# A change to a kernel

A Trainium2 kernel in raw Bass. Each change is traced through the code before it is run; then its result is given, and at the end why.

## The inputs

From the reference program:

~~~python
D_MODEL = 1024
BATCH = 1
SEQ = 256
DEPTH = 1
MLSTM_HEADS = 4
MLSTM_WIDTH = D_MODEL
MLSTM_HEAD_DIM = MLSTM_WIDTH // MLSTM_HEADS
MLSTM_CHUNK = 64
CONV_WIDTH = 4
ATTN_PATTERNS = ((128, 1), (512, 4), (2048, 16))
ATTN_GROUP_HEADS = 4
ATTN_HEAD_DIM = 128
ATTN_HEADS = ATTN_GROUP_HEADS * len(ATTN_PATTERNS)
ATTN_WIDTH = ATTN_HEADS * ATTN_HEAD_DIM
ATTN_OUT_WIDTH = ATTN_GROUP_HEADS * ATTN_HEAD_DIM
ATTN_BLOCK = 128
ALIBI_MAX_BIAS = 8.0
N_EXPERTS = 16
N_EXPERT_GROUPS = 4
EXPERTS_PER_GROUP = N_EXPERTS // N_EXPERT_GROUPS
TOP_K = 2
D_FF_EXPERT = 512
IN_SPLITS = (MLSTM_WIDTH, MLSTM_WIDTH, MLSTM_WIDTH, MLSTM_WIDTH, 2 * MLSTM_HEADS,
             ATTN_WIDTH, ATTN_WIDTH, ATTN_WIDTH, D_MODEL, D_MODEL)
IN_COLS = sum(IN_SPLITS)
EPS = 1e-6
kernel_name = "hybrid_mlstm_dilated_alibi_moe_block"
_drawn_inputs = setup_inputs
def setup_inputs(seed: int = 0) -> dict:
    key = jax.random.key(seed)
    ks = jax.random.split(key, 24)
    nrm = lambda k, shape, s: jax.random.normal(k, shape, jnp.float32) * s
    D, H = D_MODEL, MLSTM_HEADS
    i_b = nrm(ks[5], (DEPTH, H), 0.1)
    f_b = jnp.linspace(3.0, 6.0, H, dtype=jnp.float32)[None, :] + nrm(ks[6], (DEPTH, H), 0.1)
    return {
        "x": nrm(ks[0], (BATCH, SEQ, D), 1.0),
        "c": nrm(ks[1], (BATCH, D), 1.0),
        "ada_w": nrm(ks[2], (DEPTH, D, 6 * D), 0.5 * D ** -0.5),
        "ada_b": nrm(ks[3], (DEPTH, 6 * D), 0.02),
        "w_in": nrm(ks[4], (DEPTH, D, IN_COLS), D ** -0.5),
        "mlstm_conv": nrm(ks[7], (DEPTH, CONV_WIDTH, 2 * MLSTM_WIDTH), CONV_WIDTH ** -0.5),
        "mlstm_gate_b": jnp.concatenate([i_b, f_b], axis=-1),
        "mlstm_norm_g": 1.0 + nrm(ks[8], (DEPTH, MLSTM_WIDTH), 0.02),
        "w_branch_m": nrm(ks[9], (DEPTH, MLSTM_WIDTH, D), MLSTM_WIDTH ** -0.5),
        "w_branch_a": nrm(ks[10], (DEPTH, ATTN_OUT_WIDTH, D), ATTN_OUT_WIDTH ** -0.5),
        "w_out": nrm(ks[11], (DEPTH, D, D), D ** -0.5),
        "router_w": nrm(ks[12], (D, N_EXPERTS), D ** -0.5),
        "router_b": nrm(ks[13], (N_EXPERTS,), 0.01),
        "w_gate_e": nrm(ks[14], (DEPTH, N_EXPERTS, D, D_FF_EXPERT), D ** -0.5),
        "w_up_e": nrm(ks[15], (DEPTH, N_EXPERTS, D, D_FF_EXPERT), D ** -0.5),
        "w_down_e": nrm(ks[16], (DEPTH, N_EXPERTS, D_FF_EXPERT, D), D_FF_EXPERT ** -0.5),
        "norm_mix_g": 1.0 + nrm(ks[17], (DEPTH, D), 0.02),
        "norm_ffn_g": 1.0 + nrm(ks[18], (DEPTH, D), 0.02),
        "final_norm_g": 1.0 + nrm(ks[19], (D,), 0.02),
    }
def setup_inputs(seed=0):
    import zlib
    import numpy as np
    out = dict(_drawn_inputs(seed))
    spreads = {}
    factors = {'mlstm_norm_g': 8.0, 'norm_mix_g': 5.663, 'norm_ffn_g': 2.811, 'final_norm_g': 2.838}
    for name, (base, spread) in spreads.items():
        noise = np.random.default_rng([zlib.crc32(name.encode()), seed]).standard_normal(out[name].shape)
        drawn = base * np.exp(spread * noise) if base else spread * noise
        out[name] = __import__('jax').numpy.asarray(drawn.astype(out[name].dtype))
    for name, factor in factors.items():
        out[name] = (out[name] * factor).astype(out[name].dtype)
    return out
~~~

## The kernel

This version passes the check below. Parts that the changes do not touch are left out, as marked.

~~~python
import math
from contextlib import ExitStack
import concourse.bass as bass
from concourse import mybir
ALU = mybir.AluOpType
ACT = mybir.ActivationFunctionType
F32 = mybir.dt.float32
F32R = mybir.dt.float32r
I32 = mybir.dt.int32
AX_X = mybir.AxisListType.X
P = 128
D = 1024
KT = D // P
T = 256
TT = T // P
NB = 512
KB = 4
EPS = 1e-6
NEG = -1e30
MH, MD = 4, 256
AH, AD, AG = 12, 128, 3
AM = AH // AG
PATTERNS = ((128, 1), (512, 4), (2048, 16))
NE, FF = 16, 512
GROUPS, PER = 4, 4
SLOTS = 64
VISITS = T // SLOTS
RAW, RING = 4, 3
IF_AT = 4 * D
IF_N = 2 * MH
IN_GROUPS = (
    [("qk", c, True) for c in range(0, 2 * D, NB)]
    + [("vm", c, False) for c in range(2 * D, 3 * D, NB)]
    + [("qa", c, True) for c in range(IF_AT + IF_N, IF_AT + IF_N + 1536, NB)]
    + [("ka", c, True) for c in range(IF_AT + IF_N + 1536, IF_AT + IF_N + 3072, NB)]
    + [("va", c, False) for c in range(IF_AT + IF_N + 3072, IF_AT + IF_N + 4608, NB)]
    + [("o", c, False) for c in range(3 * D, 4 * D, NB)]
    + [("gm", c, True) for c in range(IF_AT + IF_N + 4608, IF_AT + IF_N + 4608 + D, NB)]
    + [("ga", c, True) for c in range(IF_AT + IF_N + 4608 + D, IF_AT + IF_N + 4608 + 2 * D, NB)]
)
GROUP_LIST = IN_GROUPS + [("bm", 0, True), ("bm", NB, True), ("ba", 0, True), ("ba", NB, True),
                          ("wo", 0, False), ("wo", NB, False)]
EARLY = 3
BLOCKS = [(_g, _h * KB, _h == 0, _h == 1) for _h in range(2) for _g in range(EARLY)]
for _g, (_kind, _c, _cm) in list(enumerate(GROUP_LIST))[EARLY:]:
    _halves = 1 if _kind == "ba" else 2
    for _h in range(_halves):
        BLOCKS.append((_g, _h * KB, _h == 0, _h == _halves - 1))
LAST_BLOCK = {g: b for b, (g, _, _, end) in enumerate(BLOCKS) if end}
NBLK = len(BLOCKS)
# ... lines 51 to 56 stand in the diff
M_SCALE_AT = 22
MASKS_AT = 24
SCORE_A_AT = [28, 31, 34, 37]
TURN_A_AT = [30, 33, 36, 39]
VALUE_A_AT = [31, 34, 37, 40]
M_OUT_AT = 35
M_TURN_AT = [BLK_IN - 2, BLK_IN - 1]
FFN_COL_AT, SHIFT_LOGIT_AT = (42, 43), 44
# ... lines 65 to 75 stand in the diff
    if _s in ADA_AT:
        STREAM.append(("ada", ADA_AT[_s]))
POS = {item: n for n, item in enumerate(STREAM)}
QUADS = NE // 4
PAIRS = NE // 2
RSLOTS = 16
PARTS = [(matrix, half) for matrix in ("gate", "up", "down") for half in range(2)]
NPART = len(PARTS)
def build(nc, A, out):
    with ExitStack() as ctx:
# ... lines 86 to 88 left out
        def at(name, kib, shape, dt=F32):
            return nc.alloc_sbuf_tensor_at(name, shape, dt, offset=base + int(kib * K))
# ... lines 91 to 99 left out
        def sem(name):
            return ctx.enter_context(nc.semaphore(name))
        raw = [at(f"raw{i}", 8 * i, [P, KB, NB]) for i in range(RAW)]
        hi = [at(f"hi{i}", 32 + 8 * i, [P, KB, NB], F32R) for i in range(RING)]
        lo = [at(f"lo{i}", 56 + 8 * i, [P, KB, NB], F32R) for i in range(RING)]
        u_hi = at("u_hi", 80, [P, KT, T], F32R)
        u_lo = at("u_lo", 88, [P, KT, T], F32R)
        hm_hi = at("hm_hi", 80, [P, KT, T], F32R)
        hm_lo = at("hm_lo", 88, [P, KT, T], F32R)
        qk_m = at("qk_m", 96, [P, 2 * KT, T])
        v_m = at("v_m", 112, [P, TT, D])
# ... lines 111 to 117 stand in the diff
        k_a = at("k_a", 132, [P, AH, T])
        v_a = at("v_a", 144, [P, TT, AH * AD])
        y_hi = at("y_hi", 120, [P, KT, T], F32R)
        y_lo = at("y_lo", 128, [P, KT, T], F32R)
        x_in = at("x_in", 156, [P, TT, D])
        prob = at("prob", 156, [P, 1152])
        ha_hi = at("ha_hi", 156, [P, AM, T], F32R)
        ha_lo = at("ha_lo", 160, [P, AM, T], F32R)
        h_m = at("h_m", 164, [P, TT, D])
        x_res = at("x_res", 164, [P, TT, D])
        mod = at("mod", 172, [P, 4, D])
        ha_f32 = at("ha_f32", 188, [P, AM, T])
        ring = [at(f"ring{i}", k, [P, KB * FF]) for i, k in enumerate(
            (80, 88, 140, 148, 104, 112, 0, 8, 16, 24, 40, 64, 48, 72, 32, 56))]
        scratch = at("scratch", 96, [P, TT, D])
        xg_lo = at("xg_lo", 96, [P, TT, D], F32R)
        x_hat = at("x_hat", 120, [P, TT, D])
        xe_t = at("xe_t", 120, [P, KT, 4 * SLOTS])
        x_res_t = [at("x_res_t0", 160, [P, KB, T]), at("x_res_t1", 128, [P, KB, T])]
        xg_hi = at("xg_hi", 128, [P, TT, D], F32R)
        result = at("result", 128, [P, TT, D])
# ... lines 139 to 141 left out
        rt = at("rt", 156, [P, 16, TT, NE])
# ... lines 143 to 153 left out
        ident = small("ident", [P, P])
        ones = small("ones", [P, P])
# ... lines 156 to 167 left out
        vec = small("vec", [P, 104])
        rows = turned[:, 1, 0:P]
        cs = small("cs", [P, KT])
        st = small("st", [P, 40])
        chan = small("chan", [P, 3, KT])
        w_if = small("w_if", [P, KT, IF_N])
        wif = small("wif", [P, KT, 2 * IF_N], F32R)
        gate_b = small("gate_b", [P, IF_N])
# ... lines 176 to 179 left out
        rw = small("rw", [P, KT, NE])
        rb = small("rb", [P, NE])
        ffn_col = small("ffn_col", [P, 2, KT])
        logit_shift = small("logit_shift", [P, NE])
        w_pair = small("w_pair", [P, TT, 2])
        w_slot = small("w_slot", [P, 2])
        many = small("many", [P, 2])
        many_i = small("many_i", [P, 2], I32)
        ps = [ctx.enter_context(nc.psum_tensor(f"ps{i}", [P, 512], F32)) for i in range(8)]
# ... lines 189 to 195 stand in the diff
        pool_step, act_step, dve_step = sem("pool_step"), sem("act_step"), sem("dve_step")
        pe_side, act_side, dve_side = sem("pe_side"), sem("act_side"), sem("dve_side")
        qk_ready = sem("qk_ready")
        x_again, fin_loaded = sem("x_again"), sem("fin_loaded")
        ring_loaded = [sem(f"ring_loaded{i}") for i in range(RSLOTS)]
        group_used = sem("group_used")
        lo_split = sem("lo_split")
        onehot_ready, slots_turned, gathered, xe_act, xe_dve, scat_ready, scattered = (sem(n) for n in (
            "onehot_ready", "slots_turned", "gathered", "xe_act", "xe_dve", "scat_ready", "scattered"))
        sg_ready, he_ready, he_turned, he_t_ready, y_out, y_hi_ready, y_split = (sem(n) for n in (
            "sg_ready", "he_ready", "he_turned", "he_t_ready", "y_out", "y_hi_ready", "y_split"))
        moe_done, out_ready, stored = (sem(n) for n in ("moe_done", "out_ready", "stored"))
# ... lines 208 to 223 stand in the diff
                    pe.append("gates"); dve.append("gate_abs"); act += ["gate_exp", "gate_ln"]
                    dve += ["gate_1p", "lf"]
                if s == MASKS_AT:
                    dve.append("masks")
                if s == CUMSUM_AT:
                    pe.append("cumsum"); dve.append("neg_g")
                if s == GATE_T_AT:
                    pe.append("gate_t"); dve.append("run_min")
                if s == GATE_BACK_AT:
                    pe.append("gate_back"); dve.append("m_neg"); act.append("floor")
                if s in SCORE_M_AT:
                    h = SCORE_M_AT.index(s)
                    pe.append(f"m_score{h}"); dve.append(f"m_log{h}"); act.append(f"m_exp{h}"); dve.append(f"m_p{h}")
                if s in VALUE_M_AT:
                    h = VALUE_M_AT.index(s)
                    pe.append(f"m_val{h}"); act.append(f"m_num{h}")
                if s == M_SCALE_AT:
                    dve.append("m_var"); act.append("m_sqrt"); dve.append("m_scale")
                if s in TURN_A_AT:
                    h = TURN_A_AT.index(s)
                    pe.append(f"a_turn{h}"); act.append(f"a_turned{h}")
                if s in VALUE_A_AT:
                    h = VALUE_A_AT.index(s)
                    pe.append(f"a_val{h}"); act.append(f"a_out{h}")
                if s in SCORE_A_AT:
                    h = SCORE_A_AT.index(s)
# ... lines 250 to 280 left out
        def after(eng, *events):
            for e in events:
                engine, count = where[e]
                eng.wait_ge(side_sem[engine], count)
        def event(ins, name):
            engine, count = where[name]
            made[engine] += 1
            assert made[engine] == count, (name, made[engine], count)
            ins.then_inc(side_sem[engine], 1)
        def stepper(eng, s):
            count = [0]
            def step(ins):
                count[0] += 1
                ins.then_inc(s, 1)
                eng.wait_ge(s, count[0])
# ... lines 296 to 299 left out
        def banks_of(g):
            n = g if g < EARLY else (g - EARLY) % 2
            return 2 * n, 2 * n + 1
        def evacuated(eng, g):
# ... lines 304 to 307 left out
            eng.wait_ge(evac_dve if e == "dve" else evac_act, groups.index(g) + 1)
        def raw_here(eng, item):
            n = POS[item]
            eng.wait_ge(raw_loaded[n % RAW], 16 * (n // RAW + 1))
            return raw[n % RAW]
        def used_up(eng, item):
# ... lines 314 to 330 stand in the diff
            return A[w][0].rearrange("(k p) n -> p k n", p=P)[:, k0:k0 + KB, c:c + NB]
        def hm_bank(h, k):
            return ps[(0, 1, 4, 5)[2 * h + k // 2]][:, (k % 2) * T:(k % 2 + 1) * T]
        m_i, m_f, m_abs, m_lf, m_cum, m_ng, m_g, m_floor, m_den, m_ss, m_rec, m_tmp = range(12)
        block = ctx.enter_context(nc.Block())
        @block.sync
# ... lines 337 to 347 stand in the diff
                if item == ("w", BLK_IN + 4):
                    after(sp, "hm_t1")
                    sp.dma_start(x_res[:], A["x"][0].rearrange("(t p) n -> p t n", p=P)).then_inc(x_again, 16)
            matrices = {"gate": A["w_gate_e"][0], "up": A["w_up_e"][0], "down": A["w_down_e"][0]}
            def load(slot, p, part, e):
                matrix, half = PARTS[part]
                w = matrices[matrix][(2 * p + e) % NE].rearrange("(k p) n -> p k n", p=P)
                k = w.shape[1] // 2
                sp.dma_start(ring[slot][:].rearrange("p (k n) -> p k n", k=k), w[:, half * k:(half + 1) * k, :]
# ... lines 357 to 360 left out
            sp.wait_ge(block_done, BLK_IN + 4)
            load_group(0)
            load_group(1)
            after(sp, "y_lo1")
            load_group(2)
            used_up(sp, STREAM[-1])
            load_group(3)
            load_group(4)
            for g in range(5, 8):
                sp.wait_ge(block_done, NBLK - 7 + g)
                load_group(g)
            after(sp, "x1_1_t1")
            sp.dma_start(fin_g[:], A["final_norm_g"].rearrange("(a n) -> a n", a=1).broadcast_to([P, D])).then_inc(fin_loaded, 16)
            for g in range(RSLOTS // 2, PAIRS * NPART):
                sp.wait_ge(group_used, g - RSLOTS // 2 + 1)
# ... lines 376 to 378 left out
            with sp.If(again == 1):
                with sp.Fori(0, VISITS - 1) as v:
                    for p in range(PAIRS):
                        sp.wait_ge(group_used, PAIRS * NPART * v + (PAIRS * NPART + p * NPART))
# ... lines 383 to 385 left out
            for t in range(TT):
                sp.wait_ge(out_ready, t + 1)
                sp.dma_start(out[0, t * P:(t + 1) * P, :], result[:, t, :]).then_inc(stored, 16)
            sp.wait_ge(stored, 16 * TT)
        @block.gpsimd
        def _(pool):
            step = stepper(pool, pool_step)
            step(nc.gpsimd.memset(ones[:], 1.0))
            step(nc.gpsimd.memset(neg_tri[:], 0.0))
            nc.gpsimd.affine_select(out=ident[:], in_=neg_tri[:], compare_op=ALU.not_equal, fill=1.0, base=0,
                                    pattern=[[-1, P]], channel_multiplier=1).then_inc(consts_ready, 1)
            nc.gpsimd.affine_select(out=tri_le[:], in_=ones[:], compare_op=ALU.is_ge, fill=0.0, base=0,
# ... lines 398 to 402 left out
            nc.gpsimd.memset(mod[:], 0.0).then_inc(acc_zero, 1)
# ... lines 404 to 406 left out
            nc.gpsimd.affine_select(out=tri_lt, in_=ones[:], compare_op=ALU.is_ge, fill=0.0, base=-1,
                                    pattern=[[1, P]], channel_multiplier=-1).then_inc(consts_ready, 1)
            for t in range(TT):
                after(pool, f"x_hat{t}")
                nc.gpsimd.tensor_tensor(xg_lo[:, t, :], x_hat[:, t, :], xg_hi[:, t, :].bitcast(F32), ALU.subtract
                                        ).then_inc(lo_split, 1)
        @block.scalar
        def _(act):
            A_ = nc.scalar.activation
# ... lines 416 to 421 stand in the diff
            act.dma_start(rows[0:64, :], A["mlstm_conv"][0].rearrange("j (c p) -> (j c) p", p=P)).then_inc(rows_loaded, 16)
            act.dma_start(rows[64:72, :], A["norm_mix_g"][0].rearrange("(c p) -> c p", p=P)).then_inc(rows_loaded, 16)
            act.dma_start(rows[72:80, :], A["mlstm_norm_g"][0].rearrange("(c p) -> c p", p=P)).then_inc(rows_loaded, 16)
            act.dma_start(rows[80:96, :], A["ada_b"][0, 0:2 * D].rearrange("(c p) -> c p", p=P)).then_inc(rows_loaded, 16)
            act.dma_start(rows[96:104, :], A["norm_ffn_g"][0].rearrange("(c p) -> c p", p=P)).then_inc(rows_loaded, 16)
            act.wait_ge(c_loaded, 16)
            event(A_(cs[:], cs[:], ACT.Silu), "c_silu")
            act.wait_ge(x_loaded, 16)
            step(A_(h_m[:, 0, :], x_in[:, 0, :], ACT.Square, accum_out=st[:, 0:1]))
# ... lines 431 to 440 stand in the diff
            event(ins, "x_up")
            def u_split_hi(j):
                after(act, "x_up", f"chan{j}")
                for k in range(KB * j, KB * (j + 1)):
                    ins = A_(u_hi[:, k, :], x_t[:, k, :], ACT.Identity, scale=chan[:, 2, k:k + 1], bias=chan[:, 0, k:k + 1])
                event(ins, f"u_hi{j}")
            split_hi(0)
            u_split_hi(0)
            split_hi(1)
            for s in range(NBLK):
                if s + AHEAD < NBLK:
# ... lines 452 to 457 stand in the diff
                    gq, half = CONV_AT[s]
                    act.wait_ge(block_done, LAST_BLOCK[gq] + 1)
                    for c in range(2 * half, 2 * half + 2):
                        ins = A_(qk_m[:, 4 * gq + c, :], ps[banks_of(gq)[half]][:, (c % 2) * T:(c % 2 + 1) * T], ACT.Copy,
                                 scale=vec[:, 3 * 16 + 4 * gq + c:3 * 16 + 4 * gq + c + 1])
                    event(ins, f"conv{s}")
                if s - 1 in CONV_AT and CONV_AT[s - 1][1] == 1:
                    gq = CONV_AT[s - 1][0]
                    evacuated(act, gq)
                    A_(qk_m[:, 4 * gq:4 * gq + 4, :], qk_m[:, 4 * gq:4 * gq + 4, :], ACT.Silu).then_inc(qk_ready, 1)
                g, _, _, end = BLOCKS[s]
                kind, _, _ = GROUP_LIST[g]
                if end and evac_engine(g) == "act":
                    act.wait_ge(block_done, s + 1)
                    first = min(x for x, (n, _, _) in enumerate(GROUP_LIST) if n == kind)
                    j = g - first
                    banks = banks_of(g)
                    func = ACT.Sigmoid if kind in ("o", "gm", "ga") else ACT.Copy
                    if kind == "o" and j == 0:
                        after(act, "m_val3")
                    if kind == "gm" and j == 0:
                        after(act, "m_val3")
                    if kind == "qa" and j == 0:
                        after(act, "u_lo1")
                    dst = {"vm": v_m, "va": v_a, "o": sig_o, "qa": q_a, "ka": k_a, "gm": sig_gm, "ga": sig_ga}[kind]
                    for n, bank in enumerate(banks):
                        if kind in ("vm", "va", "o"):
                            view, src = dst[:, n, j * NB:(j + 1) * NB], ps[bank][:]
                        else:
                            view = dst[:, 4 * j + 2 * n:4 * j + 2 * n + 2, :]
                            src = ps[bank][:].rearrange("p (c t) -> p c t", c=2)
# ... lines 489 to 575 left out
            def fill_xe(kb, cols, bank):
                for kk in (2 * kb, 2 * kb + 1):
                    ins = A_(xe_t[:, kk, 0:cols], ps[bank][:, (kk % 2) * T:(kk % 2) * T + cols], ACT.Identity,
                             scale=ffn_col[:, 1, kk:kk + 1], bias=ffn_col[:, 0, kk:kk + 1])
                ins.then_inc(xe_act, 1)
            def gate_silu(n):
                act.wait_ge(group_used, n * NPART + 2)
                A_(sg[:], ps[4][:], ACT.Silu).then_inc(sg_ready, 1)
# ... lines 584 to 603 left out
            with act.If(again == 1):
                with act.Fori(0, (VISITS - 1) * PAIRS) as i:
# ... lines 606 to 611 left out
                    A_(sg[:], ps[4][:], ACT.Silu).then_inc(sg_ready, 1)
# ... lines 613 to 618 left out
            A_(st[:, 31:32], st[:, 2:3], ACT.Sqrt)
            for t in range(TT):
                act.wait_ge(moe_done, t + 1)
                for h in range(2):
                    ins = A_(squares[:], ps[2 * t + h][:], ACT.Square, scale=1.0 / 32.0,
                             accum_out=st[:, 16 + 2 * t + h:17 + 2 * t + h])
# ... lines 625 to 627 left out
                after(act, f"x2_var{t}")
                event(A_(st[:, 32 + t:33 + t], st[:, 20 + t:21 + t], ACT.Sqrt), f"x2_sqrt{t}")
        @block.vector
        def _(dve):
            V = nc.vector
            step = stepper(dve, dve_step)
# ... lines 634 to 679 stand in the diff
                event(V.scalar_tensor_tensor(out=chan[:, 2, half], in0=chan[:, 1, half], scalar=1.0,
                                             in1=vec[:, 64 + KB * j:68 + KB * j], op0=ALU.add, op1=ALU.mult), f"chan{j}")
                after(dve, "x_up", f"chan{j}")
                for k in range(KB * j, KB * (j + 1)):
# ... lines 684 to 703 stand in the diff
                if s == 0:
                    ada(6)
                    ada(7)
                    split_lo(EARLY)
# ... lines 708 to 713 stand in the diff
                if s in CONV_AT:
                    gq, half = CONV_AT[s]
                    after(dve, f"conv{s}")
                    for back in (1, 2, 3):
                        for c in range(2 * half, 2 * half + 2):
                            tap = (3 - back) * 16 + 4 * gq + c
                            src = ps[banks_of(gq)[half]][:, (c % 2) * T:(c % 2 + 1) * T]
                            dst = qk_m[:, 4 * gq + c, back:T]
                            ins = V.scalar_tensor_tensor(out=dst, in0=src[:, 0:T - back], scalar=vec[:, tap:tap + 1],
                                                         in1=dst, op0=ALU.mult, op1=ALU.add)
# ... lines 724 to 728 left out
                kind, col, _ = GROUP_LIST[g]
                banks = banks_of(g)
                if end and kind in ("bm", "ba", "wo") and s < NBLK - 1:
                    dve.wait_ge(block_done, s + 1)
                if end and kind == "bm":
                    j = col // NB
                    for n, bank in enumerate(banks):
                        view = sig_gm[:, 4 * j + 2 * n:4 * j + 2 * n + 2, :]
                        ins = V.tensor_tensor(view, ps[bank][:].rearrange("p (c t) -> p c t", c=2), view, ALU.mult)
# ... lines 738 to 849 left out
                if s in SCORE_A_AT:
# ... lines 851 to 854 left out
                    for n in range(AG):
# ... lines 856 to 861 left out
                        src = ps[5][:, n * T:(n + 1) * T] if n < 2 else ps[6][:, 0:T]
# ... lines 863 to 878 left out
                if s in M_TURN_AT:
                    h = M_TURN_AT.index(s)
                    after(dve, f"hm_hi{h}")
                    for k in range(KB):
                        kk = KB * h + k
# ... lines 884 to 985 left out
            def split_y():
                V.tensor_tensor(y_lo_e[:], y_e[:], y_hi_e[:].bitcast(F32), ALU.subtract).then_inc(y_split, 1)
# ... lines 988 to 1049 left out
            for t in range(TT):
                after(dve, f"x2_ss{t}")
                event(V.tensor_scalar(st[:, 20 + t:21 + t], st[:, 16 + 2 * t:17 + 2 * t], st[:, 17 + 2 * t:18 + 2 * t], EPS,
                                      ALU.add, ALU.add), f"x2_var{t}")
                after(dve, f"x2_sqrt{t}")
                step(V.reciprocal(st[:, 34 + t:35 + t], st[:, 32 + t:33 + t]))
                for h in range(2):
                    ins = V.scalar_tensor_tensor(out=result[:, t, h * NB:(h + 1) * NB], in0=ps[2 * t + h][:],
                                                 scalar=st[:, 34 + t:35 + t], in1=fin_g[:, h * NB:(h + 1) * NB],
                                                 op0=ALU.mult, op1=ALU.mult)
                ins.then_inc(out_ready, 1)
        @block.tensor
# ... lines 1062 to 1100 stand in the diff
                    evacuated(pe, g - EARLY if g < EARLY + 2 else g - 2)
                if g == 21:
                    after(pe, f"hm_lo{k0 // KB}")
                if g == 23:
                    after(pe, "ha_lo")
# ... lines 1106 to 1116 stand in the diff
                            for n, (w, x) in enumerate(((w_hi, x_hi), (w_hi, x_lo), (w_lo, x_hi))):
                                ins = mm(dst, w[:, k, cols], x[:, k0 + k, :],
                                         start=(first and c % 2 == 0 and k == 0 and n == 0),
                                         stop=(end and k == KB - 1 and n == 2), skip_group_check=True)
                else:
                    for t in range(TT):
                        rows_t = slice(t * P, (t + 1) * P)
                        for k in range(KB):
                            for n, (w, x) in enumerate(((w_hi, x_hi), (w_hi, x_lo), (w_lo, x_hi))):
                                ins = mm(ps[banks[t]][:], x[:, k0 + k, rows_t], w[:, k, :],
                                         start=(first and k == 0 and n == 0), stop=(end and k == KB - 1 and n == 2))
# ... lines 1128 to 1137 stand in the diff
                    at_t = t * 2 * IF_N
                    for k in range(KT):
                        mm(ps[6][:, at_t:at_t + 2 * IF_N], u_hi[:, k, t * P:(t + 1) * P], wif[:, k, :],
                           start=(k == 0), stop=(k == KT - 1), skip_group_check=True)
                        ins = mm(ps[6][:, at_t:at_t + IF_N], u_lo[:, k, t * P:(t + 1) * P], wif[:, k, 0:IF_N],
                                 start=False, stop=(k == KT - 1), skip_group_check=True)
                    if t == TT - 1:
                        event(ins, "gates")
                if s == CUMSUM_AT:
                    after(pe, "lf")
                    mm(ps[6][:, 0:MH], tri_le[:], gm[:, m_lf, 0, :], start=True, stop=True)
                    mm(ps[6][:, MH:2 * MH], ones[:], gm[:, m_lf, 0, :], start=True, stop=False)
                    event(mm(ps[6][:, MH:2 * MH], tri_le[:], gm[:, m_lf, 1, :], start=False, stop=True), "cumsum")
                if s == GATE_T_AT:
                    after(pe, "neg_g")
                    for t in range(TT):
                        ins = tr(ps[7][0:MH, t * P:(t + 1) * P], gm[:, m_ng, t, :], ident[:])
                    event(ins, "gate_t")
                if s == GATE_BACK_AT:
                    after(pe, "run_min")
                    for t in range(TT):
                        ins = tr(ps[6][:, t * MH:(t + 1) * MH], run_row[:, t * P:(t + 1) * P], ident[0:MH, 0:MH])
                    event(ins, "gate_back")
                if s in SCORE_M_AT:
                    h = SCORE_M_AT.index(s)
# ... lines 1163 to 1198 left out
                if s in VALUE_A_AT:
# ... lines 1200 to 1206 left out
                    for n in range(AG):
                        cols = slice((n * AM + h) * AD, (n * AM + h + 1) * AD)
                        mm(ps[7][:, 0:T], v_a[:, 0, cols], turned[:, n, 0:T], start=(n == 0), stop=False, skip_group_check=True)
                        ins = mm(ps[7][:, P:T], v_a[:, 1, cols], turned[:, n, T:384], start=False, stop=(n == AG - 1),
                                 skip_group_check=True)
                    event(ins, f"a_val{h}")
                if s in SCORE_A_AT:
                    h = SCORE_A_AT.index(s)
# ... lines 1215 to 1219 left out
                    for n in range(AG):
                        head = n * AM + h
                        mm(ps[4][:, n * P:(n + 1) * P], q_a[:, head, 0:P], k_a[:, head, 0:P], start=True, stop=True)
                        dst = ps[5][:, n * T:(n + 1) * T] if n < 2 else ps[6][:, 0:T]
                        ins = mm(dst, q_a[:, head, P:T], k_a[:, head, :], start=True, stop=True)
                    event(ins, f"a_score{h}")
                if s in M_TURN_AT:
                    h = M_TURN_AT.index(s)
# ... lines 1228 to 1230 left out
                    else:
                        after(pe, "a_turned3")
                    for k in range(KB):
                        for t in range(TT):
                            ins = tr(hm_bank(h, k)[:, t * P:(t + 1) * P],
# ... lines 1236 to 1242 stand in the diff
                        ins = mm(ps[6][:, KT * m + k:KT * m + k + 1], mod[:, 1 + m, k * P:(k + 1) * P], ones[:, 0:1],
                                 start=True, stop=True)
                    if m == 1:
                        event(ins, "ffn_col")
                if s == SHIFT_LOGIT_AT:
                    after(pe, "rw_scaled", "a_out3")
                    for k in range(KT):
                        ins = mm(ps[7][:, 0:NE], ffn_col[:, 0, k:k + 1].broadcast_to([P, P]), rw[:, k, :],
                                 start=(k == 0), stop=(k == KT - 1))
                    event(ins, "shift_logit")
                if s in BCAST_AT:
                    i = BCAST_AT[s]
                    after(pe, *(("hm_lo1",) if i == 0 else ("logit_shift",)))
                    for n in range(2):
                        ins = mm(ps[4 + 2 * (i % 2) + n][:], ones[:], mod[:, i, n * NB:(n + 1) * NB], start=True, stop=True)
                    event(ins, f"bcast{i}")
                if s == LAST_BLOCK[25] + 1:
                    after(pe, "x1_0", "mod0")
                    for t in range(TT):
                        for k in range(KB):
                            ins = tr(ps[4 + t][:, k * P:(k + 1) * P], x_res[:, t, k * P:(k + 1) * P], ident[:])
                    event(ins, "x1_turn0")
            def logits(t, h):
                for k in range(KB):
                    ins = mm(ps[0][:, t * NE:(t + 1) * NE], x_res_t[h][:, k, t * P:(t + 1) * P], rw_scaled[:, KB * h + k, :],
# ... lines 1268 to 1298 left out
            def gather_part(kb, cols, bank):
                for kk in (2 * kb, 2 * kb + 1):
                    dst = ps[bank][:, (kk % 2) * T:(kk % 2) * T + cols]
# ... lines 1302 to 1305 left out
            def gate_or_up(bank, half, slots, col):
                for k in range(KB):
                    kk = KB * half + k
# ... lines 1309 to 1313 left out
            def down(half, slots):
                for k in range(2):
                    kk = 2 * half + k
# ... lines 1317 to 1352 left out
            for p in range(PAIRS):
                col = (p % 2) * 2 * SLOTS
# ... lines 1355 to 1440 left out
~~~

## The check

Each version is built for the chip and then run in the instruction-level simulator with its race detector on. The run must end, and the outputs must be finite and agree with the reference within bounds. A version can fail by a data race, a semaphore race, a deadlock, NaN or inf, wrong values, a read of memory that it has not written, or a refusal by the build. The simulator fills memory that was never written with NaN and refuses most reads of bytes that still belong to an earlier tile.

## Change 1, to the kernel above

~~~diff
--- before.py
+++ after.py
@@ -51,6 +51,7 @@
 BLK_IN = 2 * len(IN_GROUPS)
 AHEAD = RING - 1
 CONV_AT = {3: (0, 0), 4: (0, 1), 5: (1, 0), 6: (1, 1), 7: (2, 0), 8: (3, 0), 9: (3, 1), 10: (2, 1)}
+WIF_AT = 6
 GATES_AT, CUMSUM_AT, GATE_T_AT, GATE_BACK_AT = 9, 11, 12, 13
 SCORE_M_AT = [14 + 2 * h for h in range(MH)]
 VALUE_M_AT = [15 + 2 * h for h in range(MH)]
@@ -65,11 +66,10 @@
 BCAST_AT = {45: 0, 46: 3}
 ADA_FIRST = 8
 ADA_REST = 16
-ADA_PE = (0,)
-ADA_DVE = (1, 4, 5, 2, 3, 6, 7)
 ADA_AT = {s: ADA_FIRST + i for i, s in enumerate([12, 13, 14, 15, 17, 18, 19, 21, 22, 23, 25, 26, 27, 30, 33, 36])}
-STREAM = ([("ada", a) for a in (0, 1, 4, 5)] + [("w", 0), ("w", 1), ("ada", 2), ("ada", 3), ("w", 2)]
-          + [("ada", 6), ("ada", 7), ("w", 3)])
+FIRST = ([("ada", a) for a in range(4)] + [("w", 0), ("w", 1), ("ada", 4), ("ada", 5), ("w", 2), ("ada", 6), ("ada", 7),
+                                           ("w", 3)])
+STREAM = [item for item in FIRST if item[0] == "w"]
 for _s in range(2, NBLK):
     if _s + AHEAD < NBLK:
         STREAM.append(("w", _s + AHEAD))
@@ -111,7 +111,8 @@
         sig_o = at("sig_o", 96, [P, TT, D])
         sig_gm = at("sig_gm", 104, [P, KT, T])
         sig_ga = at("sig_ga", 112, [P, KT, T])
-        acc_a = at("acc_a", 120, [P, 2 * D])
+        acc_a = at("acc_a", 120, [P, 2, D])
+        first_ada = [at(f"first_ada{a}", k, [P, 2, 2, NB]) for a, k in enumerate((96, 104, 112, 144, 48, 72, 164, 156))]
         u_f32 = at("u_f32", 128, [P, KT, T])
         x_t = at("x_t", 136, [P, KT, T])
         q_a = at("q_a", 120, [P, AH, T])
@@ -189,7 +190,8 @@
         x_loaded, c_loaded, rows_loaded, small_loaded, bias_loaded = (sem(n) for n in (
             "x_loaded", "c_loaded", "rows_loaded", "small_loaded", "bias_loaded"))
         raw_loaded = [sem(f"raw_loaded{i}") for i in range(RAW)]
-        ada_done, ada_turned = sem("ada_done"), sem("ada_turned")
+        ada_landed = [sem(f"ada_landed{a}") for a in range(ADA_FIRST)]
+        ada_done = sem("ada_done")
         hi_ready, lo_ready, block_done = sem("hi_ready"), sem("lo_ready"), sem("block_done")
         evac_act, evac_dve = sem("evac_act"), sem("evac_dve")
         consts_ready, acc_zero = sem("consts_ready"), sem("acc_zero")
@@ -208,16 +210,18 @@
         order = {"pe": [], "act": [], "dve": []}
         def plan():
             pe, act, dve = order["pe"], order["act"], order["dve"]
-            pe += ["x_t", "vec_t", "mod_col0"]
-            act += ["c_silu", "x_ss", "x_sqrt", "x_up", "u_hi0"]
-            dve += ["x_var", "x_norm", "vec", "chan0", "u_f32_0", "u_lo0"]
+            pe += ["vec_t", "x_t", "mod_col0"]
+            act += ["c_silu", "x_ss", "x_sqrt", "x_norm", "x_up", "u_hi0"]
+            dve += ["x_var", "x_rms", "vec", "chan0", "u_f32_0"] + [f"u_lo0_{k}" for k in range(KB)]
             for s in range(NBLK):
                 if s == 0:
                     dve += ["chan1", "u_f32_1"]
                 if s == 1:
-                    act += ["u_hi1", "wif_hi"]; dve += ["u_lo1", "wif_lo"]
+                    act.append("u_hi1"); dve.append("u_lo1")
                 if s == EARLY - 1:
                     pe.append("mod_col1")
+                if s == WIF_AT:
+                    act.append("wif_hi"); dve.append("wif_lo")
                 if s in CONV_AT:
                     act.append(f"conv{s}")
                 if s == GATES_AT:
@@ -314,17 +318,13 @@
             kind, n = item
             if kind == "w":
                 eng.wait_ge(lo_ready, n + 1)
-            elif n in ADA_PE:
-                eng.wait_ge(ada_turned, ADA_PE.index(n) + 1)
             else:
-                eng.wait_ge(ada_done, ada_count(n))
-        def ada_count(a):
-            return ADA_DVE.index(a) + 1 if a < ADA_FIRST else a + 1 - len(ADA_PE)
+                eng.wait_ge(ada_done, n + 1)
         def block_source(item):
             kind, n = item
             if kind == "ada":
-                c, h = n // 2, n % 2
-                return A["ada_w"][0].rearrange("(p k) n -> p k n", k=KT)[:, KB * h:KB * (h + 1), c * NB:(c + 1) * NB]
+                h, k = (n - ADA_FIRST) // KT, (n - ADA_FIRST) % KT
+                return A["ada_w"][0].rearrange("(p k) (a n) -> p k a n", k=KT, n=NB)[:, k, KB * (h + 1):KB * (h + 2), :]
             g, k0, _, _ = BLOCKS[n]
             name, c, _ = GROUP_LIST[g]
             w = {"bm": "w_branch_m", "ba": "w_branch_a", "wo": "w_out"}.get(name, "w_in")
@@ -337,11 +337,31 @@
         def _(sp):
             sp.dma_start(cs[:], A["c"].rearrange("b (p k) -> (b p) k", k=KT)).then_inc(c_loaded, 16)
             sp.dma_start(x_in[:], A["x"][0].rearrange("(t p) n -> p t n", p=P)).then_inc(x_loaded, 16)
+            ada_first = A["ada_w"][0].rearrange("(p k) (m n) -> p k m n", k=KT, m=6)
+            for kind, n in FIRST:
+                if kind == "w":
+                    sp.dma_start(raw[n][:], block_source((kind, n))).then_inc(raw_loaded[n], 16)
+                else:
+                    if n == 6:
+                        after(sp, "x_ss")
+                    if n == 7:
+                        after(sp, "x_t")
+                    j, k = n // KB, 2 * (n % KB)
+                    for i in range(2):
+                        sp.dma_start(first_ada[n][:, i], ada_first[:, k + i, 0:2, j * NB:(j + 1) * NB]
+                                     ).then_inc(ada_landed[n], 16)
             for n, item in enumerate(STREAM):
-                if n >= RAW:
-                    used_up(sp, STREAM[n - RAW])
+                if n < RAW:
+                    continue
+                used_up(sp, STREAM[n - RAW])
                 sp.dma_start(raw[n % RAW][:], block_source(item)).then_inc(raw_loaded[n % RAW], 16)
                 if item == ("w", EARLY + 1):
+                    sp.dma_start(w_if[:], A["w_in"][0].rearrange("(k p) n -> p k n", p=P)[:, :, IF_AT:IF_AT + IF_N]
+                                 ).then_inc(small_loaded, 16)
+                    sp.dma_start(gate_b[:], A["mlstm_gate_b"][0:1, :].broadcast_to([P, IF_N])).then_inc(small_loaded, 16)
+                    sp.dma_start(rw[:], A["router_w"].rearrange("(k p) n -> p k n", p=P)).then_inc(small_loaded, 16)
+                    sp.dma_start(rb[:], A["router_b"].rearrange("(a n) -> a n", a=1).broadcast_to([P, NE])
+                                 ).then_inc(small_loaded, 16)
                     sp.wait_ge(acc_zero, 1)
                     sp.dma_start(mod[0:1, :, :], A["ada_b"][0:1, 2 * D:6 * D].rearrange("a (m n) -> a m n", m=4)
                                  ).then_inc(bias_loaded, 16)
@@ -416,6 +436,8 @@
             step = stepper(act, act_step)
             def split_hi(b):
                 src = raw_here(act, ("w", b))
+                if b == 2:
+                    act.wait_ge(ada_done, 5)
                 if b >= RING:
                     act.wait_ge(block_done, b - RING + 1)
                 nc.scalar.copy(hi[b % RING][:], src[:]).then_inc(hi_ready, 1)
@@ -431,10 +453,10 @@
             event(A_(h_m[:, 0, :], x_in[:, 1, :], ACT.Square, accum_out=st[:, 1:2]), "x_ss")
             after(act, "x_var")
             event(A_(st[:, 4:6], st[:, 2:4], ACT.Sqrt), "x_sqrt")
-            act.dma_start(w_if[:], A["w_in"][0].rearrange("(k p) n -> p k n", p=P)[:, :, IF_AT:IF_AT + IF_N]).then_inc(small_loaded, 16)
-            act.dma_start(gate_b[:], A["mlstm_gate_b"][0:1, :].broadcast_to([P, IF_N])).then_inc(small_loaded, 16)
-            act.dma_start(rw[:], A["router_w"].rearrange("(k p) n -> p k n", p=P)).then_inc(small_loaded, 16)
-            act.dma_start(rb[:], A["router_b"].rearrange("(a n) -> a n", a=1).broadcast_to([P, NE])).then_inc(small_loaded, 16)
+            after(act, "x_rms")
+            for t in range(TT):
+                ins = A_(x_in[:, t, :], x_in[:, t, :], ACT.Copy, scale=st[:, 6 + t:7 + t])
+            event(ins, "x_norm")
             after(act, "x_t")
             for n in range(4):
                 ins = nc.scalar.copy(x_t[:, 2 * n:2 * n + 2, :], ps[4 + n][:].rearrange("p (c t) -> p c t", c=2))
@@ -452,6 +474,7 @@
                     split_hi(s + AHEAD)
                 if s == 1:
                     u_split_hi(1)
+                if s == WIF_AT:
                     act.wait_ge(small_loaded, 64)
                     event(nc.scalar.copy(wif[:, :, 0:IF_N], w_if[:]), "wif_hi")
                 if s in CONV_AT:
@@ -634,46 +657,47 @@
             ramp = rt[:, 15, 0, :]
             def split_lo(b):
                 dve.wait_ge(hi_ready, b + 1)
+                if b == 2:
+                    dve.wait_ge(ada_done, 6)
                 src = raw[POS[("w", b)] % RAW]
                 V.tensor_tensor(lo[b % RING][:], src[:], hi[b % RING][:].bitcast(F32), ALU.subtract
                                 ).then_inc(lo_ready, 1)
             def ada(a):
+                if a < ADA_FIRST:
+                    j = a // KB
+                    dve.wait_ge(ada_landed[a], 32)
+                    dst = acc_a[:, :, j * NB:(j + 1) * NB]
+                    if a % KB:
+                        dve.wait_ge(ada_done, a)
+                    for i in range(2):
+                        kk = 2 * (a % KB) + i
+                        if kk == 0:
+                            step(V.tensor_scalar(dst, first_ada[a][:, i], cs[:, 0:1], None, ALU.mult))
+                            continue
+                        ins = V.scalar_tensor_tensor(out=dst, in0=first_ada[a][:, i], scalar=cs[:, kk:kk + 1], in1=dst,
+                                                     op0=ALU.mult, op1=ALU.add)
+                        if i == 0:
+                            step(ins)
+                    ins.then_inc(ada_done, 1)
+                    return
                 src = raw_here(dve, ("ada", a))
-                fresh = a < ADA_FIRST and (a % 2 == 0 or a - 1 in ADA_PE)
-                if a % 2 and not fresh:
-                    dve.wait_ge(ada_done, ada_count(a - 1))
+                h, k = (a - ADA_FIRST) // KT, (a - ADA_FIRST) % KT
                 if a == ADA_FIRST:
                     dve.wait_ge(bias_loaded, 16)
-                col = (a // 2) * NB
-                dst = acc_a[:, col:col + NB] if a < ADA_FIRST else (
-                    mod[:, (col - 2 * D) // D, (col % D):(col % D) + NB])
-                for k in range(KB):
-                    kk = KB * (a % 2) + k
-                    if fresh and k == 0:
-                        ins = V.tensor_scalar(dst, src[:, k, :], cs[:, kk:kk + 1], None, ALU.mult)
-                    else:
-                        ins = V.scalar_tensor_tensor(out=dst, in0=src[:, k, :], scalar=cs[:, kk:kk + 1], in1=dst,
-                                                     op0=ALU.mult, op1=ALU.add)
-                    if k < KB - 1:
-                        step(ins)
-                    else:
-                        ins.then_inc(ada_done, 1)
+                if k:
+                    dve.wait_ge(ada_done, a)
+                dst = mod[:, 2 * h:2 * h + 2, :].rearrange("p m n -> p (m n)")
+                V.scalar_tensor_tensor(out=dst, in0=src[:].rearrange("p k n -> p (k n)"), scalar=cs[:, k:k + 1], in1=dst,
+                                       op0=ALU.mult, op1=ALU.add).then_inc(ada_done, 1)
             def inv_rms(ss, var, name):
                 event(V.tensor_scalar(var, ss, 1.0 / D, EPS, ALU.mult, ALU.add), name)
             after(dve, "x_ss")
             inv_rms(st[:, 0:2], st[:, 2:4], "x_var")
             after(dve, "x_sqrt")
-            step(V.reciprocal(st[:, 6:8], st[:, 4:6]))
-            for t in range(TT):
-                ins = V.tensor_scalar(x_in[:, t, :], x_in[:, t, :], st[:, 6 + t:7 + t], None, ALU.mult)
-            event(ins, "x_norm")
+            event(V.reciprocal(st[:, 6:8], st[:, 4:6]), "x_rms")
             after(dve, "c_silu")
             def modulate(j, bank):
-                if j == 0:
-                    after(dve, "vec_t")
-                    event(V.tensor_copy(vec[:], ps[0][:, 0:104]), "vec")
-                    after(dve, "vec")
-                after(dve, f"mod_col{j}")
+                after(dve, "vec", f"mod_col{j}")
                 half = slice(KB * j, KB * (j + 1))
                 step(V.tensor_tensor(chan[:, 0:2, half], ps[bank][:, 0:2 * KT].rearrange("p (a k) -> p a k", a=2)[:, :, half],
                                      vec[:, 80:96].rearrange("p (a k) -> p a k", a=2)[:, :, half], ALU.add))
@@ -684,20 +708,29 @@
                     ins = V.tensor_scalar(u_f32[:, k, :], x_t[:, k, :], chan[:, 2, k:k + 1], chan[:, 0, k:k + 1],
                                           ALU.mult, ALU.add)
                 event(ins, f"u_f32_{j}")
+            def split_first():
+                dve.wait_ge(hi_ready, 1)
+                after(dve, "u_f32_0", "u_hi0")
+                for k in range(KB):
+                    ins = V.tensor_tensor(lo[0][:, k, :], raw[0][:, k, :], hi[0][:, k, :].bitcast(F32), ALU.subtract)
+                    if k == KB - 1:
+                        ins.then_inc(lo_ready, 1)
+                    event(V.tensor_tensor(u_lo[:, k, :], u_f32[:, k, :], u_hi[:, k, :].bitcast(F32), ALU.subtract), f"u_lo0_{k}")
             def u_split_lo(j):
                 after(dve, f"u_f32_{j}", f"u_hi{j}")
                 half = slice(KB * j, KB * (j + 1))
                 event(V.tensor_tensor(u_lo[:, half, :], u_f32[:, half, :], u_hi[:, half, :].bitcast(F32), ALU.subtract),
                       f"u_lo{j}")
-            ada(1)
+            for a in range(4):
+                ada(a)
+                if a == 0:
+                    after(dve, "vec_t")
+                    event(V.tensor_copy(vec[:], ps[0][:, 0:104]), "vec")
+            modulate(0, 1)
+            split_first()
+            split_lo(1)
             ada(4)
             ada(5)
-            modulate(0, 1)
-            split_lo(0)
-            u_split_lo(0)
-            split_lo(1)
-            ada(2)
-            ada(3)
             for s in range(NBLK):
                 if s + AHEAD < NBLK and s != 1:
                     split_lo(s + AHEAD)
@@ -708,6 +741,7 @@
                     modulate(1, 7)
                 if s == 1:
                     u_split_lo(1)
+                if s == WIF_AT:
                     after(dve, "wif_hi")
                     event(V.tensor_tensor(wif[:, :, IF_N:2 * IF_N], w_if[:], wif[:, :, 0:IF_N].bitcast(F32), ALU.subtract),
                           "wif_lo")
@@ -1062,39 +1096,25 @@
         def _(pe):
             mm, tr = nc.tensor.matmul, nc.tensor.transpose
             pe.wait_ge(consts_ready, 2)
-            def ada_pe(a):
-                src = raw_here(pe, ("ada", a))
-                for c in range(KB):
-                    n = (a // 2) * KB + c
-                    for k in range(KB):
-                        kk = KB * (a % 2) + k
-                        ins = mm(ps[1][:, n:n + 1], src[:, k, c * P:(c + 1) * P], cs[:, kk:kk + 1],
-                                 start=(a == 0 and c == 0 and k == 0), stop=False, skip_group_check=True)
-                ins.then_inc(ada_turned, 1)
-            def mod_columns(j, m, bank):
-                pe.wait_ge(ada_done, ada_count((1, 5, 3, 7)[2 * j + m]))
-                for c in range(KB):
-                    n = KT * m + KB * j + c
-                    ins = mm(ps[bank][:, n:n + 1], acc_a[:, n * P:(n + 1) * P], ones[:, 0:1],
-                             start=(j == 1 and m == 0 and c == 0), stop=True, skip_group_check=True)
-                if m == 1:
-                    event(ins, f"mod_col{j}")
-            after(pe, "c_silu")
-            ada_pe(0)
+            def mod_columns(j, bank):
+                pe.wait_ge(ada_done, 4 * (j + 1))
+                for m in range(2):
+                    for c in range(KB):
+                        n = KT * m + KB * j + c
+                        ins = mm(ps[bank][:, n:n + 1], acc_a[:, m, (KB * j + c) * P:(KB * j + c + 1) * P], ones[:, 0:1],
+                                 start=(m == 0 and c == 0), stop=True, skip_group_check=True)
+                event(ins, f"mod_col{j}")
+            pe.wait_ge(rows_loaded, 80)
+            event(tr(ps[0][:, 0:104], rows[0:104, :], ident[0:104, 0:104]), "vec_t")
             after(pe, "x_norm")
             for k in range(KT):
                 for t in range(TT):
                     ins = tr(ps[4 + k // 2][:, (k % 2) * T + t * P:(k % 2) * T + (t + 1) * P],
                              x_in[:, t, k * P:(k + 1) * P], ident[:])
             event(ins, "x_t")
-            pe.wait_ge(rows_loaded, 80)
-            event(tr(ps[0][:, 0:104], rows[0:104, :], ident[0:104, 0:104]), "vec_t")
-            mod_columns(0, 0, 1)
-            mod_columns(0, 1, 1)
+            mod_columns(0, 1)
             for s, (g, k0, first, end) in enumerate(BLOCKS):
                 kind, _, channel_major = GROUP_LIST[g]
-                if s == 0:
-                    after(pe, "u_lo0", "x_up")
                 if s == EARLY:
                     after(pe, "u_lo1")
                 if first and g >= EARLY:
@@ -1106,11 +1126,24 @@
                 if g == 25:
                     after(pe, f"y_lo{k0 // KB}")
                 x_hi, x_lo = {"bm": (hm_hi, hm_lo), "ba": (ha_hi, ha_lo), "wo": (y_hi, y_lo)}.get(kind, (u_hi, u_lo))
-                pe.wait_ge(lo_ready, s + 1)
+                if s:
+                    pe.wait_ge(lo_ready, s + 1)
                 w_hi, w_lo = hi[s % RING], lo[s % RING]
                 banks = banks_of(g)
-                if channel_major:
+                if s == 0:
+                    for k in range(KB):
+                        after(pe, f"u_lo0_{k}")
+                        for c in range(4):
+                            dst = ps[banks[c // 2]][:, (c % 2) * T:(c % 2 + 1) * T]
+                            cols = slice(c * P, (c + 1) * P)
+                            for n, (w, x) in enumerate(((w_hi, x_hi), (w_hi, x_lo), (w_lo, x_hi))):
+                                ins = mm(dst, w[:, k, cols], x[:, k, :], start=(c % 2 == 0 and k == 0 and n == 0), stop=False,
+                                         skip_group_check=True)
+                elif channel_major:
                     for c in range(4):
+                        if s == EARLY - 1 and c == 2:
+                            after(pe, "x_up")
+                            mod_columns(1, 7)
                         dst = ps[banks[c // 2]][:, (c % 2) * T:(c % 2 + 1) * T]
                         cols = slice(c * P, (c + 1) * P)
                         for k in range(KB):
@@ -1128,10 +1161,6 @@
                         if s == NBLK - 1 and t == 0:
                             event(ins, "wo_t0")
                 ins.then_inc(block_done, 1)
-                if s == EARLY - 2:
-                    mod_columns(1, 0, 7)
-                if s == EARLY - 1:
-                    mod_columns(1, 1, 7)
                 if s in (GATES_AT - 1, GATES_AT):
                     after(pe, "wif_lo")
                     t = s - (GATES_AT - 1)
@@ -1236,7 +1265,7 @@
                                      h_m[:, t, (KB * h + k) * P:(KB * h + k + 1) * P], ident[:])
                     event(ins, f"hm_t{h}")
                 if s in FFN_COL_AT:
-                    pe.wait_ge(ada_done, ada_count(ADA_FIRST + ADA_REST - 1))
+                    pe.wait_ge(ada_done, ADA_FIRST + ADA_REST)
                     after(pe, "a_turned3")
                     m = FFN_COL_AT.index(s)
                     for k in range(KT):
~~~

### Trace

1. Hunks in order.
- Constants: `WIF_AT = 6`; `ADA_PE` and `ADA_DVE` go. `FIRST` lists twelve opening loads, and `STREAM` keeps only its w items.
- Buffers: `acc_a` becomes [P, 2, D] at 120. Eight `first_ada` buffers of 8 KiB appear at 96, 104, 112, 144, 48, 72, 164, 156.
- Semaphores: `ada_landed[0..7]` added, `ada_turned` dropped.
- Plan: `vec_t` before `x_t`; `x_norm` moves to act; `x_rms` and `u_lo0_0..3` are new; `wif_*` move to s=6.
- `used_up` and `block_source`: later ada items become one k row by 2048 columns.
- sync: the first loads, and four small loads moved from act.
- scalar: guard in `split_hi(2)`, `x_norm`, wif at 6.
- vector: guard in `split_lo(2)`, new `ada`, `split_first`, new order.
- tensor: `ada_pe` removed, `mod_columns` rewritten, k-outer block 0, `mod_columns(1, 7)` inside block 2.
- FFN_COL waits for 24.

2. Does `POS` still match the raw slots? `STREAM` starts w0..w3, so POS is 0..3. FIRST loads use `raw[n]` and `raw_loaded[n]`, each 16, and `raw_here` waits 16*(n//4+1)=16. The stream loop skips n<4. At n=4 the item is w4, after `used_up(w0)`, that is lo_ready>=1. The slots agree.

3. First ada layout. The source view is `(p k) (m n) -> p k m n` with m=6, n=1024; slice `[:, k+i, 0:2, j*512:(j+1)*512]` is [P,2,512], the shape of `first_ada[n][:, i]` (2048 fp32 = 8 KiB in all). For n=0, j=0 and k=0,1; n=3 has k=6,7; n=4 has j=1 and k=0,1; n=7 has j=1 and k=6,7. On DVE `kk = 2 * (a % KB) + i` gives the same rows, and cs was loaded `(p k)`. Two DMAs raise `ada_landed` to 32, and the wait is 32, the full total. The values are right.

4. Accumulation hazards. a=0: i=0 does `step(tensor_scalar)` and waits, i=1 increments ada_done. a=1 waits ada_done>=1, its i=0 steps, i=1 increments. a=4 begins afresh in columns 512..1023 of each m. a=5 waits for 5, a=7 for 7. Every read-after-write on DVE has its semaphore, which the Trainium skill's VectorE page demands since the drain alone does not order it.

5. Do the borrowed buffers collide with other data?
- ada4 at 48 is hi[2]. `split_hi(2)` waits ada_done>=5, that is, ada(4) complete.
- ada5 at 72 is lo[2]. `split_lo(2)` waits 6.
- ada6 at 164 is h_m, where both Squares dump. SP waits `x_ss`, the event on the second, and ScalarE is FIFO.
- ada7 at 156 is x_in. SP waits `x_t`; the PE transposes that read x_in follow `x_norm`, itself after the Squares.
- ada0,1 at 96..112 lie under qk_m. Its first writer is conv3, after block_done>=4. Block 3 needs lo_ready>=4, which DVE gives only after ada(7).
- ada2 at 112 is v_m and ada3 at 144 is v_a. Their writes wait for later blocks.
- acc_a 120..128, u_f32 128..136 and x_t 136..144 do not touch 144..152. q_a over acc_a waits `u_lo1`, behind chan1 and mod_col1.

The printed lines cover each of these; early users in omitted lines cannot be checked.

6. Could the SP waits close a cycle? Before ada6 and ada7 SP has issued x, c, ada0..5 and w0..w2. `x_ss` needs x and c only. `x_t` needs rows (act's own DMAs), then x_var, x_sqrt, x_rms, x_norm. DVE gives x_var and x_rms before its first ada. No part of that chain needs w3 or ada6.

7. Event order against `made`. Act code: c_silu, x_ss, x_sqrt, x_norm, x_up, u_hi0, u_hi1, then wif_hi before conv6; plan identical. DVE: x_var, x_rms, vec (inside the ada loop after a=0), chan0, u_f32_0, u_lo0_0..3, chan1, u_f32_1, u_lo1; identical. PE: vec_t, x_t, mod_col0, mod_col1 at s=2. No printed use of the old name `u_lo0` remains.

8. `x_norm` on ScalarE: Copy with a [P,1] pointer scale, the form conv uses, in place in SBUF. st[:,6:8] comes from `x_rms`, which is waited. This is legal and ordered.

9. Start of PE. vec_t writes ps0, x_t writes ps4..7, `mod_columns(0, 1)` waits ada_done>=4 and writes ps1 columns 0..3 and 8..11, start only at the first. By the PSUM page of the Trainium skill that start clears the bank's bits, so the other columns overwrite. `modulate` reads exactly those halves. acc_a[:, m, (4j+c)*128...] matches column KT*m+KB*j+c.

10. Block 0 dropped its waits on lo_ready, `u_lo0` and `x_up`. Is lo[0] ready? DVE writes lo[0][:, k] and then the u_lo slice whose completion gives `u_lo0_k`; PE waits that before k. VectorE is strict FIFO, so the later event covers the former write. hi[0] is covered by DVE's hi_ready>=1, and u_hi by its wait on `u_hi0`. ps0's vec read and ps1's chan read precede u_lo0_0 on DVE. For each bank, k=0 with even c starts, odd c finds clear bits and overwrites, k=1..3 add. Block 3 later adds on top with first False.

11. Is the x_up wait too late? Block 2 writes ps4 at c=0, while `after(pe, "x_up")` stands at c==2. Act reads ps4..7 for x_up. But PE has already waited u_lo0_0, which waits u_hi0, whose act code waits x_up. The order holds through that chain. At c==2 ps7 is free for mod_columns(1), with start on its first column.

12. Deadlock round block 2. PE needs ada_done>=8 there. DVE after split_first: split_lo(1), ada4, ada5, split_lo(2), ada6, ada7, split_lo(3), then modulate(1,7). split_lo(3) needs hi_ready 4; act's split_hi(3) needs block_done>=1, which block 0 gives. Nothing needed by ada7 waits for block 2. Act's u_split_hi(1) waits chan1 only after split_hi(3). The loop is open.

13. Later ada. a=8: h=0,k=0, source columns 2048..4095, dst mod[:,0:2,:]. a=15: k=7, waits 15. a=16: h=1,k=0, columns 4096..6143, dst mod[:,2:4,:], no earlier sum to wait for; the bias was waited at a=8. a=23 makes ada_done 24, as FFN_COL wants. Raw [P,4,512] flattens to [P,2048], the size of dst. Bcast at 45 follows that PE wait.

14. Small loads: four DMAs at w4 give 64; act waits 64 at s=6. wif_lo waits wif_hi, and PE waits wif_lo at s=8. gate_b and rw are read later, behind the same chain as far as printed. SP's following wait on acc_zero depends only on pool.

15. Weighing: no fault found. The riskiest new access is block 2's write to ps4 before its `x_up` wait, beside block 0's read of lo[0] without lo_ready. The first is closed by `after(act, "x_up", f"chan{j}")` behind u_hi0, the second by `after(pe, f"u_lo0_{k}")`. The remaining doubt is omitted lines using a dropped name or one of the borrowed regions. The forecast is a pass.

Verdict before the run: it passes the check (chance of passing: 84 in 100).

### Result

The version passed the check. It also gave the right result on a Trainium2 chip.

## Why change 1 passed

A near version failed with a data race:

~~~text
RaceCondition: Single-core race (core 0)
WRITE(lo2_58) without proper synchronization with prior op READ(first_ada5_74) which is DVE instruction #30, but this WRITE is only synchronized with DVE instructions through #29.
[cut]
~~~

From that version to this one:

~~~diff
--- before.py
+++ after.py
@@ -658,4 +658,6 @@
             def split_lo(b):
                 dve.wait_ge(hi_ready, b + 1)
+                if b == 2:
+                    dve.wait_ge(ada_done, 6)
                 src = raw[POS[("w", b)] % RAW]
                 V.tensor_tensor(lo[b % RING][:], src[:], hi[b % RING][:].bitcast(F32), ALU.subtract
~~~

Eight opening loads borrow memory that has a later owner. `first_ada[5]` sits at 72, and `lo[2]` is at 56 + 8 * 2 = 72, so the two are the same 8 KiB. VectorE reads `first_ada[5]` in `ada(5)`; the first loop trip then runs `split_lo(2)`, which writes `lo[2]` on the same engine.

In `ada`, only the i = 0 instruction goes through `step`, which waits. The last one merely does `ins.then_inc(ada_done, 1)`. Before `split_lo(2)` nothing else waits for it: `hi_ready` >= 3 rests on `ada_done` >= 5, that is, on `ada(4)`. `dve.wait_ge(ada_done, 6)` closes this, since the sixth increment belongs to the last instruction of `ada(5)`.

The near version lacks just these two lines. Its message names `WRITE(lo2_58)` against `READ(first_ada5_74)`, DVE instruction #30, with synchronization only through #29. These are likely the i = 1 and i = 0 instructions of `ada(5)`.

The deciding rule comes from the message: for two compute instructions on VectorE, the checker does not take queue order as ordering a read before a later overwrite. The VectorE page measures the missing order for a read after a write. The near version's harm on a chip was not run.

The trace in hindsight. The forecast was right. Step 5 decided it: it pairs 72 with `lo[2]` and 48 with `hi[2]`, and gives the waits 6 and 5. It does not say that the wait at 72 orders VectorE against its own unwaited last read, and step 15 ranks two other accesses as riskiest.

Recounted, the slots 0 to 3, `ada_landed` 32, ps1 columns 0..3 and 8..11, `block_done` >= 4 for conv3, `block_done` >= 1 for `split_hi(3)`, source columns from 2048 and 4096, and the final 24 all hold.

Step 5 and the doubt in step 15 rested on left-out lines, as did the reads of `gate_b` and `rw` in step 14; the pass settles these for the checker. Step 10's cover of `lo[0]` by a later VectorE event also passed.

To carry over. When a change lends a buffer to an early load, find the last instruction that reads the loan and check that a wait or an explicit drain orders the owner's first writer after it (the wait may be for that instruction's own increment or for a later one that covers it, directly or through other engines), even when both run on VectorE and the earlier steps of the same chain are already waited.
